# A change to a kernel

A Trainium2 kernel in Tile for eight cores. Each change is traced through the code before it is run; then its result is given, and at the end why.

## The inputs

From the reference program:

~~~python
D_MODEL = 1024
BATCH = 1
SEQ = 512
DEPTH = 2
GRID_W = 64
CTX_LEN = 256
FOUR_GROUPS = 4
FOUR_GC = D_MODEL // 8
FOUR_WIDTH = FOUR_GROUPS * FOUR_GC
NA_HEADS = 8
NA_HEAD_DIM = D_MODEL // 16
NA_WIDTH = NA_HEADS * NA_HEAD_DIM
NA_WIN_ROWS = 8
NA_WIN_COLS = 16
POOL_SIZES = (2, 4, 8, 16)
POOL_GC = D_MODEL // len(POOL_SIZES)
MLP_HIDDEN = 4 * D_MODEL
N_MOD = 6
RMS_EPS = 1e-6
N_EVEN = (DEPTH + 1) // 2
N_ODD = DEPTH // 2
kernel_name = "hybrid_fnet_natten_pool_dit_block"
_drawn_inputs = setup_float32
def setup_float32(seed: int = 0) -> dict:
    key = jax.random.key(0)
    ks = jax.random.split(key, 20)
    f32 = jnp.float32
    n = lambda k, s: jax.random.normal(k, s, f32)
    return {
        "x": n(ks[0], (BATCH, SEQ, D_MODEL)),
        "c": n(ks[1], (BATCH, D_MODEL)),
        "ctx": n(ks[2], (BATCH, CTX_LEN, D_MODEL)),
        "c_ctx": n(ks[3], (D_MODEL,)),
        "w_mod": n(ks[4], (DEPTH, D_MODEL, N_MOD * D_MODEL)) * D_MODEL ** -0.5,
        "b_mod": n(ks[5], (DEPTH, N_MOD * D_MODEL)) * 0.02,
        "norm1_g": 1.0 + 0.02 * n(ks[6], (DEPTH, D_MODEL)),
        "norm2_g": 1.0 + 0.02 * n(ks[7], (DEPTH, D_MODEL)),
        "w_in_even": n(ks[8], (N_EVEN, D_MODEL, FOUR_WIDTH + 3 * NA_WIDTH)) * D_MODEL ** -0.5,
        "w_four": n(ks[9], (N_EVEN, FOUR_GROUPS, FOUR_GC, FOUR_GC)) * FOUR_GC ** -0.5,
        "q_norm_g": 1.0 + 0.02 * n(ks[10], (N_EVEN, NA_HEAD_DIM)),
        "k_norm_g": 1.0 + 0.02 * n(ks[11], (N_EVEN, NA_HEAD_DIM)),
        "rpb": 0.1 * n(ks[12], (N_EVEN, NA_HEADS, 2 * NA_WIN_ROWS - 1, 2 * NA_WIN_COLS - 1)),
        "w_out_even": n(ks[13], (N_EVEN, FOUR_WIDTH + NA_WIDTH, D_MODEL)) * (FOUR_WIDTH + NA_WIDTH) ** -0.5,
        "w_pool": n(ks[14], (N_ODD, len(POOL_SIZES), POOL_GC, POOL_GC)) * POOL_GC ** -0.5,
        "pool_scale": 1.0 + 0.1 * n(ks[15], (N_ODD, D_MODEL)),
        "w_mlp1": n(ks[16], (DEPTH, D_MODEL, MLP_HIDDEN)) * D_MODEL ** -0.5,
        "w_mlp2": n(ks[17], (DEPTH, MLP_HIDDEN, D_MODEL)) * MLP_HIDDEN ** -0.5,
    }
def setup_float32(seed=0):
    import zlib
    import numpy as np
    out = dict(_drawn_inputs(seed))
    spreads = {}
    factors = {'norm1_g': 6.137, 'norm2_g': 2.75, 'q_norm_g': 8.0, 'k_norm_g': 8.0, 'rpb': 8.0}
    for name, (base, spread) in spreads.items():
        noise = np.random.default_rng([zlib.crc32(name.encode()), seed]).standard_normal(out[name].shape)
        drawn = base * np.exp(spread * noise) if base else spread * noise
        out[name] = __import__('jax').numpy.asarray(drawn.astype(out[name].dtype))
    for name, factor in factors.items():
        out[name] = (out[name] * factor).astype(out[name].dtype)
    return out
def setup_inputs():
    return {k: jnp.asarray(v).astype(jnp.bfloat16) for k, v in setup_float32(0).items()}
~~~

## The kernel

This version passes the check below. Parts that the changes do not touch are left out, as marked.

~~~python
import math
import numpy as np
import ml_dtypes
import concourse.bass as bass
from concourse import masks, mybir
BF = mybir.dt.bfloat16
F32 = mybir.dt.float32
FH = mybir.dt.float16
AF = mybir.ActivationFunctionType
ALU = mybir.AluOpType
AX = mybir.AxisListType
GROUPS = [list(range(8))]
ALL = ("core_a", "core_b", "hbm")
def input_shard_spec():
    return {
        "x": (None, ALL, None),
        "c": (None, ALL),
        "c_ctx": (ALL,),
        "ctx": (None, ALL, None),
        "w_mod": (None, ALL, None),
        "w_four": (None, ("core_a", "core_b"), None, "hbm"),
        "rpb": (None, ALL, None, None),
        "w_mlp1": (None, None, ALL),
        "w_mlp2": (None, ALL, None),
    }
def _token_order():
    g, r, i = np.meshgrid(np.arange(8), np.arange(8), np.arange(8), indexing="ij")
    return (r * 64 + g * 8 + i).reshape(-1)
WIN_G0 = (0, 1, 3, 4)
def _tables():
# ... lines 31 to 50 left out
    for pid in range(8):
        for gi, w in enumerate((2, 4, 8, 16)):
            for t in range(64):
                tt = pid * 64 + t
                lo, hi = max(tt - w // 2, 0), min(tt + w - w // 2, 512)
                for m in range(lo, hi):
                    pm[pid, (m - pid * 64 + 8) if m - pid * 64 < 64 and m >= pid * 64 else (m - pid * 64 - 64) if m >= pid * 64 else (m - pid * 64 + 80), gi, t] += 1.0 / (hi - lo)
                pm[pid, t + 8, gi, t] -= 1.0
    flip = np.zeros((128, 8))
# ... lines 60 to 67 left out
def kernel(tc, ins, outs):
    nc = tc.nc
    ET = mybir.EngineType
    tables = _tables()
    with tc.sbuf_pool(name="sb", bufs=1) as sb, \
            tc.tile_pool(name="dr", bufs=1, space=bass.MemoryType.DRAM) as dr, \
            tc.psum_pool(name="ps", bufs=7) as pp, \
            tc.psum_pool(name="pw", bufs=1) as pw, \
            tc.manual_schedule(engines={ET.PE, ET.Activation, ET.DVE, ET.SP}):
        _body(tc, nc, ins, outs, tables, sb, dr, pp, pw)
def _body(tc, nc, ins, outs, tables, sb, dr, pp, pw):
# ... lines 79 to 82 left out
    V, A, PE, SP = nc.vector, nc.scalar, nc.tensor, nc.sync
    def T(name, shape, dt=BF, tag=None):
        return sb.tile(shape, dt, name=name, tag=tag or name)
    def PS(name, shape=(128, 512), dt=F32):
        return pp.tile(list(shape), dt, name=name, tag="ps")
    def gate(load, behind):
        tc.add_manual_dep(load.ins, behind.ins.name,
                          mybir.DependencyInfo(mybir.DependencyClass.Sync, mybir.DependencyReason.DATA), reason="load order")
# ... lines 91 to 96 left out
    A.dma_start(out=xe[64:96, :], in_=ins["ctx"][0])
    SP.dma_start(out=cc2[:, 1:2], in_=ins["c_ctx"].rearrange("(p a) -> p a", a=1))
    A.dma_start(out=cc2[:, 0:1], in_=ins["c"].rearrange("a p -> p a"))
    for h in range(2):
        SP.dma_start(out=wm[0][:, h * 1024:h * 1024 + 1024], in_=ins["w_mod"][0, :, h * 1024:h * 1024 + 1024])
    identh = T("identh", [128, 128], FH)
    masks.make_identity(nc, identh[:])
    nc.gpsimd.dma_start(out=small[:, 0:176], in_=small_d[:, 0:176])
    rows = T("rows", [96, 128])
    nc.gpsimd.dma_start(out=rows[:], in_=ins["b_mod"].rearrange("l (m p) -> (l m) p", p=128))
    pid = SP.partition_id()
    rpv = T("rpv", [8, 248])
    rb = ins["rpb"][0, 0]
    nc.gpsimd.dma_start(out=rpv[:], in_=bass.AP(tensor=rb.tensor, offset=rb.offset, ap=[[31, 8], [1, 248]]))
    gains = T("gains", [16, 128])
    nc.gpsimd.dma_start(out=gains[:], in_=ins["norm1_g"].rearrange("l (k p) -> (l k) p", p=128))
    qkg = T("qkg", [64, 2])
    nc.gpsimd.dma_start(out=qkg[:, 0:1], in_=ins["q_norm_g"].rearrange("a p -> p a"))
    nc.gpsimd.dma_start(out=qkg[:, 1:2], in_=ins["k_norm_g"].rearrange("a p -> p a"))
    win = ins["w_in_even"][0]
    w_x = T("w_x", [128, 8, 320])
    pid2 = SP.snap(pid // 2)
    def load_qkv(s):
        return SP.dma_start(out=w_x[:, :, 128 + 64 * s:192 + 64 * s],
                            in_=win[:, bass.ds(pid * 64 + (512 + 512 * s), 64)].rearrange("(k p) f -> p k f", p=128))
    load_qkv(0)
    load_qkv(1)
    def load_f(h):
        wf = win[:, bass.ds(pid2 * 128, 128)].rearrange("(k p) f -> p k f", p=128)
        SP.dma_start(out=w_x[:, 4 * h:4 * h + 4, 0:128], in_=wf[:, 4 * h:4 * h + 4])
    ident = small[:, 0:128]
    flip = small[0:8, 128:136]
    sign = small[:, 136:137]
    sel = small[0:16, 144:176].rearrange("p (j s) -> p j s", s=2)
    dftc = small[:, 176:432].rearrange("p (a b) -> p a b", a=2)
    maskc = small[:, 432:560].rearrange("p (b g i) -> p b g i", b=4, g=4)
    ones = T("ones", [128, 128])
    blk = T("blk", [128, 128])
    wsrc = T("wsrc", [128, 512])
    V.memset(wsrc[:], 0.0)
    wbank = [pw.tile([128, 512], F32, name="wps", tag="wps")]
    def warm(n, src=None):
        wps = wbank[0]
        src = wsrc[:] if src is None else src
        m = src.shape[-1]
        for _ in range(n):
            PE.matmul(wps[:, 0:m], lhsT=src[:, 0:128], rhs=src, start=True, stop=True)
    sendO = T("sendO", [128, 8, 80])
    V.memset(sendO[:, 0, 72:80], 0.0)
    V.memset(sendO[:, 7, 0:8], 0.0)
    PIECES = ((0, 0, 4), (0, 4, 4), (1, 0, 2), (1, 2, 2), (1, 4, 2), (1, 6, 2))
# ... lines 148 to 155 left out
    V.memset(ones[:], 1.0 / 1024)
    V.memset(blk[:], 0.0)
    V.memset(blk[0:64, 0:64], 1.0)
    V.memset(blk[64:128, 64:128], 1.0)
    qT = T("qT", [128, 512], FH)
    kT = T("kT", [128, 512], FH)
    kcT = T("kcT", [128, 256], FH)
    for t_ in (qT, kT, kcT):
        V.memset(t_[64:128, :], 0.0)
    vT = T("vT", [128, 512])
    V.memset(vT[64:128, 256:512], 0.0)
    class Exchanges:
        def __init__(self, cc):
            self.cc, self.n = cc, 0
        def send(self, recv, dst, src, **pattern):
            sem = self.cc.sems[self.n]
            self.n += 1
            inc = self.cc.remote_dma_broadcast_einops(dst, src, remote_sem=sem, **pattern)
            return sem, inc, recv
        def gather(self, recv, dst, src):
            return self.send(recv, dst, src, repeat="R p f -> S p R f")
        def scatter(self, recv, dst, src):
            return self.send(recv, dst, src, rearrange="R p S f -> S p R f")
        def wait(self, sent):
            self.cc.wait_inc(sent[0], sent[1], acquire=[sent[2]])
    def exchanges(recvs):
        return tc.collective(replica_groups=GROUPS, shared_outs=[r_[:] for r_ in recvs], sems=len(recvs))
    sg = T("sg", [128, 2], F32)
    junk = T("junk", [96, 512], tag="sqq")
    junk2 = T("junk2", [96, 512], tag="rkc")
    ssx = T("ssx", [96, 2], F32)
    rsx = T("rsx", [96, 1], F32)
    A.activation(out=junk[:], in_=xe[:, 0:512], func=AF.Square, accum_out=ssx[:, 0:1])
    V.scalar_tensor_tensor(out=junk2[:], in0=xe[:, 512:1024], scalar=1.0, in1=xe[:, 512:1024], op0=ALU.mult,
                           op1=ALU.mult, accum_out=ssx[:, 1:2])
    A.activation(out=sg[:], in_=cc2[:], func=AF.Exp, scale=-1.0)
    V.tensor_tensor(out=rsx[:], in0=ssx[:, 0:1], in1=ssx[:, 1:2], op=ALU.add)
    V.tensor_scalar(out=sg[:], in0=sg[:], scalar1=1.0, scalar2=None, op0=ALU.add)
    A.activation(out=rsx[:], in_=rsx[:], func=AF.Ln, scale=1.0 / 1024, bias=1e-6)
    A.activation(out=rsx[:], in_=rsx[:], func=AF.Exp, scale=-0.5)
    V.reciprocal(out=sg[:], in_=sg[:])
    V.tensor_tensor(out=sg[:], in0=sg[:], in1=cc2[:], op=ALU.mult)
    sc2 = T("sc2", [128, 4])
    xn = T("xn", [96, 1024], FH)
    def scale_xn(q):
        V.tensor_scalar(out=xn[:, q * 512:(q + 1) * 512], in0=xe[:, q * 512:(q + 1) * 512], scalar1=rsx[:, 0:1],
                        scalar2=None, op0=ALU.mult)
    V.tensor_copy(out=sc2[:, 0:2], in_=sg[:])
    scale_xn(0)
    V.tensor_tensor(out=sc2[:, 2:4], in0=sg[:], in1=sc2[:, 0:2], op=ALU.subtract)
# ... lines 206 to 208 left out
    def mods_a(js):
        for j in js:
            PE.matmul(psa[:, j, 0:4], lhsT=wm[0][:, j * 128:(j + 1) * 128], rhs=sc2[:], start=True, stop=True)
    sendA = T("sendA", [128, 16, 2], F32)
    pxn = [PS(f"pxn{q}", [128, 4, 96], FH) for q in range(2)]
    def turn_x(q):
        for k in range(4 * q, 4 * q + 4):
            PE.transpose(pxn[q][:, k % 4, :], xn[:, k * 128:(k + 1) * 128], identh[0:96, 0:96])
# ... lines 217 to 219 left out
    pflip = PS("pflip", [8, 248])
    PE.matmul(pflip[:], lhsT=flip, rhs=rpv[:], start=True, stop=True)
    mods_a(range(8, 16))
    PE.matmul(psa[:, :, 4:6], lhsT=rows[0:16, :], rhs=sel, start=True, stop=True)
    recvA = T("recvA", [128, 8, 32], F32)
    recvX = [T(f"recvX{q}", [128, 8, 2, 64], FH) for q in range(4)]
    recvC = T("recvC", [128, 2, 8, 4, 32], FH)
    with exchanges([recvA] + recvX + [recvC[:, h] for h in range(2)]) as cc:
        ex = Exchanges(cc)
        sendX = [T(f"sendX{q}", [128, 2, 64], FH) for q in range(4)]
        sendC = T("sendC", [128, 8, 32], FH)
        for q in range(4):
            src = pxn[q // 2][:, 2 * (q % 2):2 * (q % 2) + 2, 0:64]
            if q < 2:
                A.activation(out=sendX[q][:], in_=src, func=AF.Copy)
            else:
                V.tensor_copy(out=sendX[q][:], in_=src)
        A.activation(out=rpw[:].rearrange("r (d k) -> r d k", k=8)[:, 16:47, :],
                     in_=pflip[:].rearrange("r (k d) -> r d k", k=8), func=AF.Copy)
        V.tensor_reduce(out=sendA[:], in_=psa[:].rearrange("p j (h s) -> p j s h", s=2), axis=AX.X, op=ALU.add)
        sent_c = A.activation(out=sendC[:, 0:4, :], in_=pxn[0][:, :, 64:96], func=AF.Copy)
        V.tensor_copy(out=sendC[:, 4:8, :], in_=pxn[1][:, :, 64:96])
        def rows_x(d_, s_):
            return ex.gather(d_[:], d_[:].rearrange("p r k t -> p r (k t)"), s_[:].rearrange("p k t -> p (k t)"))
        xs = [rows_x(recvX[0], sendX[0])]
        a = ex.gather(recvA[:], recvA[:], sendA[:].rearrange("p a b -> p (a b)"))
        xs += [rows_x(d_, s_) for d_, s_ in zip(recvX[1:], sendX[1:])]
        xs += [rows_x(recvC[:, h], sendC[:, 4 * h:4 * h + 4]) for h in range(2)]
        for s_ in [a] + xs:
            ex.wait(s_)
# ... lines 250 to 252 left out
    xeT = T("xeT", [128, 8, 80])
    A.activation(out=xeT[:, :, 8:72], in_=pxe[:], func=AF.Copy)
    sendH = T("sendH", [128, 8, 16], tag="gains")
    bcol = T("bcol", [128, 96], F32)
    pst = PS("pst", [128, 96], BF)
    PE.transpose(pst[:], rows[:], ident[0:96, 0:96])
    A.activation(out=bcol[:], in_=pst[:], func=AF.Copy)
    gcol = T("gcol", [128, 40], F32)
    pst1 = PS("pst1", [128, 16], BF)
    PE.transpose(pst1[:], gains[:], ident[0:16, 0:16])
    A.activation(out=gcol[:, 0:16], in_=pst1[:], func=AF.Copy)
    warm(6)
    scr = dr.tile([8, 504], BF, name="scr")
    SP.dma_start(out=scr[:], in_=rpw[:])
    gate(load_qkv(2), sent_c)
    pidv = V.partition_id()
    modA = T("modA", [128, 32], F32)
    V.tensor_reduce(out=modA[:], in_=recvA[:].rearrange("p r f -> p f r"), axis=AX.X, op=ALU.add)
    s0 = scr[:]
    braw = T("braw", [128, 384])
    for hh in range(2):
        src = bass.AP(tensor=s0.tensor, offset=s0.offset + (15 - 8 * hh) * 8, ap=[[504, 8], [-8, 8], [1, 384]])
        SP.dma_start(out=braw[hh * 64:(hh + 1) * 64], in_=src)
    SP.dma_start(out=small[:, 176:560], in_=small_d[:, 176:560])
    load_f(0)
    load_f(1)
    wfo = T("wfo", [128, 64])
    SP.dma_start(out=wfo[:], in_=ins["w_four"][0, 0])
    dft = T("dft", [128, 4, 2, 256])
    SP.dma_start(out=dft[:].rearrange("p a b c -> p (a b c)"), in_=dft_d[:, :])
    w_o = T("w_o", [128, 8, 1024])
    def load_wo(h, half):
        wo = ins["w_out_even"][0][half * 512:(half + 1) * 512, h * 512:(h + 1) * 512]
        return SP.dma_start(out=w_o[half * 64:(half + 1) * 64, :, h * 512:(h + 1) * 512],
                            in_=wo.rearrange("(r p) d -> p r d", p=64))
    SP.dma_start(out=wm[0][:, 2048:3584], in_=ins["w_mod"][0, :, 2048:3584])
    SP.dma_start(out=wm[0][:, 3584:5120], in_=ins["w_mod"][0, :, 3584:5120])
    gains2 = T("gains2", [24, 128])
    SP.dma_start(out=gains2[0:16, :], in_=ins["norm2_g"].rearrange("l (k p) -> (l k) p", p=128))
    SP.dma_start(out=gains2[16:24, :], in_=ins["pool_scale"].rearrange("l (k p) -> (l k) p", p=128))
    load_wo(0, 0)
    load_wo(0, 1)
    load_wo(1, 0)
    load_wo(1, 1)
    mA = modA[:].rearrange("p (f s) -> p f s", s=2)
    gsA = T("gsA", [128, 8, 2], F32)
    V.scalar_tensor_tensor(out=gsA[:], in0=mA[:, 8:16, :], scalar=1.0,
                           in1=gcol[:, 0:8].unsqueeze(2).to_broadcast([128, 8, 2]), op0=ALU.add, op1=ALU.mult)
    wxh = T("wxh", [128, 8, 320], FH)
    wch = T("wch", [128, 8, 128], FH)
    shA = T("shA", [128, 8, 2, 2])
    def scale_wx(ks, c0, c1):
        for k in ks:
            V.tensor_scalar(out=wxh[:, k, c0:c1], in0=w_x[:, k, c0:c1], scalar1=gsA[:, k, 0:1], scalar2=None, op0=ALU.mult)
    scale_wx(range(4), 128, 256)
    V.tensor_copy(out=shA[:, :, :, 0], in_=mA[:, 0:8, :])
    V.tensor_tensor(out=shA[:, :, :, 1], in0=mA[:, 0:8, :], in1=shA[:, :, :, 0], op=ALU.subtract)
    scale_wx(range(4, 8), 128, 256)
    for k in range(8):
        A.activation(out=wch[:, k, 0:64], in_=w_x[:, k, 192:256], func=AF.Copy, scale=gsA[:, k, 1:2])
    bx = T("bx", [128, 4], F32)
    def xk(k):
        return recvX[k // 2][:, :, k % 2, :].rearrange("p r (g i) -> p g r i", g=8)
    gqk = T("gqk", [64, 1], F32)
    bm = T("bm", [128, 4, 256])
    qb = T("qb", [64, 512], FH)
    sqq = T("sqq", [128, 512])
    sqc = T("sqc", [128, 256])
    rqk = T("rqk", [128, 512], FH)
    rkc = T("rkc", [64, 256], F32)
    fT = T("fT", [128, 512])
    ab = T("ab", [128, 128])
    pqk = [PS(f"pqk{h}", [128, 256]) for h in range(2)]
    hs = [slice(0, 256), slice(256, 512)]
    def proj(dst, cols, ks, h=None):
        for k in ks:
            r_ = xk(k) if h is None else xk(k)[:, 4 * h:4 * h + 4]
            PE.matmul(dst[:], lhsT=wxh[:, k, cols], rhs=r_, start=k == 0, stop=k == 7)
    lo, hi = range(4), range(4, 8)
    proj(pqk[0], slice(128, 256), lo, 0)
    proj(pqk[1], slice(128, 256), lo, 1)
    pbx = PS("pbx")
    def shift_bias(i, c0, m, s):
        for k in range(8):
            PE.matmul(pbx[0:m, 2 * i:2 * i + 2], lhsT=w_x[:, k, c0:c0 + m], rhs=shA[:, k, s, :], start=k == 0, stop=k == 7)
    def keep_bias(i, m=128):
        V.tensor_reduce(out=bx[0:m, i:i + 1], in_=pbx[0:m, 2 * i:2 * i + 2], axis=AX.X, op=ALU.add)
    shift_bias(0, 128, 128, 0)
    keep_bias(0)
    V.tensor_copy(out=sendH[:, :, 0:8], in_=xeT[:, :, 8:16])
    V.tensor_copy(out=sendH[:, :, 8:16], in_=xeT[:, :, 64:72])
    V.scalar_tensor_tensor(out=gqk[:], in0=qkg[:, 0:1], scalar=0.125, in1=qkg[:, 1:2], op0=ALU.mult, op1=ALU.mult)
    proj(pqk[0], slice(128, 256), hi, 0)
    proj(pqk[1], slice(128, 256), hi, 1)
    pss = []
    def take_q(h):
        V.tensor_scalar(out=qb[:, hs[h]], in0=pqk[h][0:64, :], scalar1=bx[0:64, 0:1], scalar2=gqk[:], op0=ALU.add,
                        op1=ALU.mult)
    def scale_v(k, eng):
        dst, src = wxh[:, k, 256:320], w_x[:, k, 256:320]
        if eng is A:
            A.activation(out=dst, in_=src, func=AF.Copy, scale=gsA[:, k, 0:1])
            return None
        return eng.tensor_scalar(out=dst, in0=src, scalar1=gsA[:, k, 0:1], scalar2=None, op0=ALU.mult)
    for h in range(2):
        A.activation(out=sqq[:, hs[h]], in_=pqk[h][:], func=AF.Square, bias=bx[:, 0:1])
        pss.append(PS(f"pss{h}", [128, 256]))
        PE.matmul(pss[h][:], lhsT=blk[:], rhs=sqq[:, hs[h]], start=True, stop=True)
    shift_bias(2, 192, 128, 0)
    shift_bias(3, 192, 128, 1)
    for k in range(8):
        V.tensor_scalar(out=wch[:, k, 64:128], in0=w_x[:, k, 256:320], scalar1=gsA[:, k, 1:2], scalar2=None, op0=ALU.mult)
    keep_bias(2)
    keep_bias(3)
    take_q(0)
    take_q(1)
    for k in range(4, 8):
        scaled_v = scale_v(k, nc.gpsimd)
    for b in range(4):
        gate(nc.gpsimd.tensor_tensor(
            out=bm[:, b, :].rearrange("p (g r i) -> p g r i", g=4, r=8),
            in0=braw[:, (128, 64, 64, 0)[b]:(384, 320, 320, 256)[b]].rearrange("p (g i r) -> p g r i", g=4, i=8),
            in1=maskc[:, b].unsqueeze(2).to_broadcast([128, 4, 8, 8]), op=ALU.add), scaled_v)
    v_all = T("v_all", [128, 9, 128])
    nc.gpsimd.memset(v_all[:, :, 0:64], 1.0)
    pkc = PS("pkc", [128, 256])
    for k in range(8):
        PE.matmul(pkc[:], lhsT=wch[:, k, :], rhs=recvC[:, k // 4, :, k % 4, :], start=k == 0, stop=k == 7)
    pvx = PS("pvx", [128, 512])
    def rsqrt(dst, src):
        A.activation(out=dst, in_=src, func=AF.Ln, scale=1.0 / 64, bias=1e-6)
        A.activation(out=dst, in_=dst, func=AF.Exp, scale=-0.5)
    def qk_out(h):
        V.tensor_tensor(out=qT[0:64, hs[h]], in0=qb[:, hs[h]], in1=rqk[0:64, hs[h]], op=ALU.mult)
        V.scalar_tensor_tensor(out=kT[0:64, hs[h]], in0=pqk[h][64:128, :], scalar=bx[64:128, 0:1], in1=rqk[64:128, hs[h]],
                               op0=ALU.add, op1=ALU.mult)
    rsqrt(rqk[:, hs[0]], pss[0][:])
    scale_v(0, A)
    scale_v(1, A)
    qk_out(0)
    A.activation(out=sqc[:], in_=pkc[:], func=AF.Square, bias=bx[:, 3:4])
    scale_v(2, A)
    scale_v(3, A)
    proj(pvx, slice(192, 320), range(2))
    psc = pw.tile([128, 256], F32, name="psc", tag="wps")
    PE.matmul(psc[:], lhsT=blk[:], rhs=sqc[:], start=True, stop=True)
    rsqrt(rkc[:], psc[0:64, :])
    rsqrt(rqk[:, hs[1]], pss[1][:])
    proj(pvx, slice(192, 320), range(2, 8))
    V.tensor_scalar(out=vT[64:128, 0:256], in0=pkc[64:128, :], scalar1=bx[64:128, 3:4], scalar2=None, op0=ALU.add)
    V.scalar_tensor_tensor(out=kcT[0:64, :], in0=pkc[0:64, :], scalar=bx[0:64, 3:4], in1=rkc[:], op0=ALU.add, op1=ALU.mult)
    qk_out(1)
    for k in lo:
        A.activation(out=wxh[:, k, 0:128], in_=w_x[:, k, 0:128], func=AF.Copy, scale=gsA[:, k, 0:1])
    sgn = T("sgn", [128, 1], F32)
    V.tensor_copy(out=sgn[:], in_=sign)
    mx = T("mx", [128, 4], F32)
    sm = T("sm", [128, 4], F32)
    P = [T(f"P{b}", [128, 512]) for b in range(4)]
    PTs = [T(f"PT{b}", [128, 4, 128]) for b in range(4)]
    def scores(b):
        g0 = WIN_G0[b]
        psS = PS(f"psS{b}")
        PE.matmul(psS[:, 0:256], lhsT=qT[:, b * 128:(b + 1) * 128], rhs=kT[:, g0 * 64:g0 * 64 + 256],
                  start=True, stop=False)
        PE.matmul(psS[:, 0:256], lhsT=ident, rhs=bm[:, b, :], start=False, stop=True)
        PE.matmul(psS[:, 256:512], lhsT=qT[:, b * 128:(b + 1) * 128], rhs=kcT[:], start=True, stop=True)
        return psS
    def soft(b, psS):
        V.tensor_reduce(out=mx[:, b:b + 1], in_=psS[:], axis=AX.X, op=ALU.max, negate=True)
        A.activation(out=P[b][:], in_=psS[:], func=AF.Exp, bias=mx[:, b:b + 1], accum_out=sm[:, b:b + 1])
    def norm_p(b0):
        V.reciprocal(out=sm[:, b0:b0 + 2], in_=sm[:, b0:b0 + 2])
        for b in (b0, b0 + 1):
            V.tensor_scalar(out=P[b][:], in0=P[b][:], scalar1=sm[:, b:b + 1], scalar2=None, op0=ALU.mult)
    def turn(b):
        pT = PS(f"pT{b}", [128, 4, 128], BF)
        for j in range(4):
            PE.transpose(pT[:, j, :], P[b][:, j * 128:(j + 1) * 128], ident)
        return pT
    def mix(po, b):
        tiles = ((0, 1), (4, 5), (5, 6), (2, 3))[b] + (7, 8)
        for j, t in enumerate(tiles):
            PE.matmul(po, lhsT=v_all[:, t, :], rhs=PTs[b][:, j, :], start=j == 0, stop=j == 3)
    def place(b):
        return sendO[64:128, :, 8 + 16 * b:24 + 16 * b].rearrange("p r (h i) -> p r h i", i=8)
    def tokens(po):
        return po[64:128].rearrange("p (h r i) -> p r h i", h=2, r=8)
    def mods_part(l, m0, n, dst):
        psb = PS(f"psb{l}_{m0}", [128, n])
        c0 = m0 - 8 * l
        for j in range(n):
            PE.matmul(psb[:, j:j + 1], lhsT=wm[l][:, (c0 + j) * 128:(c0 + j + 1) * 128], rhs=sc2[:, 0:1],
                      start=True, stop=True)
        return A.activation(out=dst, in_=psb[:], func=AF.Copy)
    def mods_sum(recv, l, m0, n, name):
        mod = T(f"mod{name}", [128, n], F32)
        V.tensor_reduce(out=mod[:], in_=recv[:].rearrange("p r f -> p f r"), axis=AX.X, op=ALU.add)
        V.tensor_tensor(out=mod[:], in0=mod[:], in1=bcol[:, l * 48 + m0:l * 48 + m0 + n], op=ALU.add)
        return mod
    def gain(name, scale, g):
        t = T(name, [128, 8], F32)
        V.scalar_tensor_tensor(out=t[:], in0=scale, scalar=1.0, in1=g, op0=ALU.add, op1=ALU.mult)
        return t
    xab = T("xab", [128, 4, 2, 128])
    sendB = T("sendB", [128, 24], F32)
    psS = [scores(b) for b in range(4)]
    soft(0, psS[0])
    A.activation(out=vT[0:64, :], in_=pvx[64:128, :], func=AF.Identity, bias=bx[64:128, 2:3])
    scale_wx(hi, 0, 128)
    for b in range(1, 4):
        soft(b, psS[b])
    pf = [pw.tile([128, 256], F32, name="pf0", tag="wps"), PS("pf1", [128, 256])]
    for h in range(2):
        proj(pf[h], slice(0, 128), lo, h)
    pab = PS("pab", [128, 130])
    for s in range(2):
        PE.matmul(pab[:, 64 * s:64 * s + 64], lhsT=dftc[:, s, :], rhs=wfo[:], start=True, stop=True)
    for k in range(8):
        PE.matmul(pab[:, 128:130], lhsT=w_x[:, k, 0:128], rhs=shA[:, k, 0, :], start=k == 0, stop=k == 7)
    for h in range(2):
        proj(pf[h], slice(0, 128), hi, h)
    pv = PS("pv", [128, 7, 128], BF)
    for b in range(7):
        c0 = b * 128 if b < 4 else (b - 4) * 128 + 64
        PE.transpose(pv[:, b, :], vT[:, c0:c0 + 128], ident)
    V.tensor_reduce(out=bx[:, 1:2], in_=pab[:, 128:130], axis=AX.X, op=ALU.add)
    A.activation(out=ab[:], in_=pab[:, 0:128], func=AF.Copy)
    norm_p(0)
    A.activation(out=fT[:, 0:256], in_=pf[0][:], func=AF.Identity, bias=bx[:, 1:2])
    V.tensor_scalar(out=fT[:, 256:512], in0=pf[1][:], scalar1=bx[:, 1:2], scalar2=None, op0=ALU.add)
    V.tensor_copy(out=v_all[:, 0:7, 64:128], in_=pv[:, :, 0:64])
    V.tensor_copy(out=v_all[:, 7:9, 64:128], in_=pv[:, 0:2, 64:128])
    pT = [turn(b) for b in range(2)]
    norm_p(2)
    V.tensor_copy(out=PTs[0][:], in_=pT[0][:])
    A.activation(out=PTs[1][:], in_=pT[1][:], func=AF.Copy)
    pT += [turn(b) for b in range(2, 4)]
    pxa = [PS(f"pxa{h}", [128, 2, 2, 64]) for h in range(2)]
    for b in range(4):
        PE.matmul(pxa[b // 2][:, b % 2], lhsT=fT[:, b * 128:(b + 1) * 128], rhs=ab[:], start=True, stop=True)
    A.activation(out=xab[:, 0:2, :, 0:64], in_=pxa[0][:], func=AF.Copy)
    V.tensor_copy(out=xab[:, 2:4, :, 0:64], in_=pxa[1][:])
    V.tensor_scalar(out=xab[:, :, :, 64:128], in0=xab[:, :, :, 0:64], scalar1=sgn[:], scalar2=None, op0=ALU.mult)
    V.tensor_copy(out=PTs[2][:], in_=pT[2][:])
    A.activation(out=PTs[3][:], in_=pT[3][:], func=AF.Copy)
    o01 = PS("po01", [128, 256])
    mix(o01[:, 0:128], 0)
    mix(o01[:, 128:256], 1)
    for b in range(2):
        V.tensor_copy(out=place(b), in_=tokens(o01[:, 128 * b:128 * b + 128]))
    pfo = PS("pfo", [128, 256])
    for b in range(4):
        for s in range(2):
            PE.matmul(pfo[:], lhsT=xab[:, b, s, :], rhs=dft[:, b, s, :], start=(b == 0 and s == 0),
                      stop=(b == 3 and s == 1))
    o2 = PS("po2", [128, 128])
    mix(o2[:], 2)
    o3 = PS("po3", [128, 128])
    mix(o3[:], 3)
    A.activation(out=sendO[0:64, 4:8, 8:72], in_=pfo[64:128, :].rearrange("p (s j) -> p s j", j=64), func=AF.Copy)
    V.tensor_copy(out=place(2), in_=tokens(o2))
    A.activation(out=sendO[0:64, 0:4, 8:72], in_=pfo[0:64, :].rearrange("p (s j) -> p s j", j=64), func=AF.Copy)
    V.tensor_copy(out=place(3), in_=tokens(o3))
    A.activation(out=sendO[:, 0:7, 0:8], in_=sendO[:, 1:8, 8:16], func=AF.Copy)
    sent_o = V.tensor_copy(out=sendO[:, 1:8, 72:80], in_=sendO[:, 0:7, 64:72])
    mods_part(0, 16, 24, sendB[:])
    wbank[0] = pw.tile([128, 512], F32, name="wps2", tag="wps")
    recvB = T("recvB", [128, 8, 24], F32)
    recvO = T("recvO", [128, 8, 80])
    recvH = T("recvH", [128, 8, 8, 16])
    with exchanges([recvH, recvB, recvO]) as cc:
        ex = Exchanges(cc)
        h_ = ex.gather(recvH[:], recvH[:].rearrange("p r k t -> p r (k t)"), sendH[:].rearrange("p k t -> p (k t)"))
        ex.wait(h_)
        b_ = ex.gather(recvB[:], recvB[:], sendB[:])
        o_ = ex.scatter(recvO[:], recvO[:], sendO[:])
        ex.wait(b_)
        ex.wait(o_)
    w1s_0 = T("w1s_0", [128, 8, 512], tag="w_x")
    w1s_1 = T("w1s_1", [128, 8, 512], tag="w_o")
    w1 = [T(f"w1_{l}", [128, 8, 512]) for l in range(2)]
    w2 = [T(f"w2_{l}", [128, 4, 1024]) for l in range(2)]
    w_p = T("w_p", [128, 8, 256])
    pm = T("pm", [80, 4, 64])
    def load_w1(l, h):
        src = ins["w_mlp1"][l].rearrange("(k p) f -> p k f", p=128)
        return SP.dma_start(out=w1[l][:, 4 * h:4 * h + 4], in_=src[:, 4 * h:4 * h + 4])
    def load_w2(l, h):
        src = ins["w_mlp2"][l].rearrange("(k p) f -> p k f", p=128)
        return SP.dma_start(out=w2[l][:, :, 512 * h:512 * h + 512], in_=src[:, :, 512 * h:512 * h + 512])
    def load_wm1(i):
        return SP.dma_start(out=wm[1][:, i * 1024:(i + 1) * 1024], in_=ins["w_mod"][1][:, (i + 1) * 1024:(i + 2) * 1024])
    gate(load_w1(0, 0), sent_o)
    load_w1(0, 1)
    SP.dma_start(out=wm[0][:, 5120:6144], in_=ins["w_mod"][0, :, 5120:6144])
    load_wm1(0)
    pst2 = PS("pst2", [128, 24], BF)
    PE.transpose(pst2[:], gains2[:], ident[0:24, 0:24])
    A.activation(out=gcol[:, 16:40], in_=pst2[:], func=AF.Copy)
    V.tensor_copy(out=xeT[:, :, 0:8], in_=recvH[:, bass.ds(V.snap((pidv + 1) % 8), 1), :, 0:8])
    V.tensor_copy(out=xeT[:, :, 72:80], in_=recvH[:, bass.ds(V.snap((pidv + 7) % 8), 1), :, 8:16])
    mod0 = mods_sum(recvB, 0, 16, 24, "B")
    gate1, sh2_0 = mod0[:, 0:8], mod0[:, 8:16]
    gs2_0 = gain("gs2_0", mod0[:, 16:24], gcol[:, 16:24])
    sendS = T("sendS", [128, 24], F32)
    warm(2)
    def scale_w1(l, dst, gs, ks, eng):
        for k in ks:
            if eng is A:
                A.activation(out=dst[:, k, :], in_=w1[l][:, k, :], func=AF.Copy, scale=gs[:, k:k + 1])
            else:
                V.tensor_scalar(out=dst[:, k, :], in0=w1[l][:, k, :], scalar1=gs[:, k:k + 1], scalar2=None, op0=ALU.mult)
    h1 = T("h1", [128, 8, 80], F32)
    class Norm:
        def __init__(self, l, h, o):
            self.h = h[:, :, o:o + 64]
            self.sq = T(f"sq{l}", [128, 8, 64], tag="sq")
            self.pn = PS(f"pn{l}", [128, 64])
        def square(self, j, n=1):
            A.activation(out=self.sq[:, j:j + n, :], in_=self.h[:, j:j + n, :], func=AF.Square)
        def add(self, j):
            PE.matmul(self.pn[:], lhsT=ones, rhs=self.sq[:, j, :], start=j == 0, stop=j == 7)
    SPLIT = ((0, 16), (16, 16), (32, 32))
    def shift(l, sh):
        shb = T(f"shb{l}", [128, 8])
        A.activation(out=shb[:], in_=sh, func=AF.Copy)
        return shb
    class HiddenBias:
        def __init__(self, l, shb):
            self.l, self.shb = l, shb
            self.pb = PS(f"pb{l}", [128, 4, 2])
        def half(self, i):
            for j in range(4):
                for k in range(4 * i, 4 * i + 4):
                    PE.matmul(self.pb[:, j, i:i + 1], lhsT=w1[self.l][:, k, j * 128:(j + 1) * 128],
                              rhs=self.shb[:, k:k + 1], start=k % 4 == 0, stop=k % 4 == 3)
        def keep(self):
            b1 = T(f"b1_{self.l}", [128, 4], F32)
            V.tensor_reduce(out=b1[:], in_=self.pb[:], axis=AX.X, op=ALU.add)
            return b1
    def add_gated(dst, sums, gate, base, tmp):
        n, w = dst.shape[1], dst.shape[2]
        if n <= 2:
            for j in range(n):
                V.scalar_tensor_tensor(out=dst[:, j, :], in0=sums[:, j, :], scalar=gate[:, j:j + 1], in1=base[:, j, :],
                                       op0=ALU.mult, op1=ALU.add)
            return
        V.tensor_tensor(out=tmp, in0=sums, in1=gate.unsqueeze(2).to_broadcast([128, n, w]), op=ALU.mult)
        V.tensor_tensor(out=dst, in0=tmp, in1=base, op=ALU.add)
    class Mlp:
        def __init__(self, l, w, b1):
# ... lines 605 to 617 left out
        def first(self, i, rows):
            return V.tensor_copy(out=self.sendF[i][:], in_=rows)
        def front(self, norm, more=(), early=None, between=None):
# ... lines 621 to 623 left out
            A.activation(out=rs[:], in_=norm.pn[:], func=AF.Ln, bias=1e-6)
            A.activation(out=rs[:], in_=rs[:], func=AF.Exp, scale=-0.5)
            if early:
                early()
            for q, (o, n) in enumerate(SPLIT):
                if q:
                    sent = V.tensor_tensor(out=sendU[q - 1][:], in0=norm.h[:, :, o:o + n],
                                           in1=rs[:, o:o + n].unsqueeze(1).to_broadcast([128, 8, n]), op=ALU.mult)
            def rows(ex, r_, s_):
                return ex.gather(r_[:], r_[:].rearrange("p r k t -> p r (k t)"), s_[:].rearrange("p k t -> p (k t)"))
            with exchanges(self.recvF + self.recvU + [self.recvR] + [r_ for r_, _ in more]) as cc:
                ex = Exchanges(cc)
                fs = [rows(ex, r_, s_) for r_, s_ in zip(self.recvF, self.sendF)]
                ex.wait(fs[0])
                fs.append(ex.gather(self.recvR[:], self.recvR[:], rs[:, 0:16]))
                us = [rows(ex, r_, s_) for r_, s_ in zip(self.recvU, sendU)]
                self.up_first()
# ... lines 641 to 647 left out
            return sent
        def up_part(self, q, j, ks):
            o, n = SPLIT[q]
            if 0 in ks:
                self.ph[q, j] = PS(f"ph{self.l}_{q}{j}", [128, 8 * n])
            for k in ks:
                rhs = self.recvU[q - 1][:, :, k, :] if q else self.recvF[k // 4][:, :, k % 4, :]
                PE.matmul(self.ph[q, j][:], lhsT=self.w[:, k, j * 128:(j + 1) * 128], rhs=rhs, start=k == 0, stop=k == 7)
        def up_first(self):
            self.ph = {}
            for j in range(4):
                self.up_part(0, j, range(4))
        def up(self, q, js=range(4), eng=None):
            o, n = SPLIT[q]
            l, half, o = self.l, o // 32, o % 32
            def square(j):
                rv = self.rl[:, j, 0:8 * n].rearrange("p (r t) -> p r t", r=8)
                dst = self.a2[half][:, j, :, o:o + n]
                if eng is A:
                    A.activation(out=dst, in_=rv, func=AF.Square)
                else:
                    V.tensor_tensor(out=dst, in0=rv, in1=rv, op=ALU.mult)
            late = []
            for j in js:
                self.up_part(q, j, range(8) if q else range(4, 8))
                ph = self.ph[q, j]
                src = ph[:]
                if q == 0:
                    src = self.un[:, j, :]
                    V.tensor_tensor(out=src, in0=ph[:], in1=self.recvR[:].rearrange("p r t -> p (r t)"), op=ALU.mult)
                self.last = A.activation(out=self.rl[:, j, 0:8 * n], in_=src, func=AF.Relu, bias=self.b1[:, j:j + 1])
                late.append(j)
                if q or len(late) == 2:
                    square(late.pop(0))
            for j in late:
                square(j)
        def mult(self, dst, half, j, k):
            PE.matmul(dst, lhsT=w2[self.l][:, k, j * 128:(j + 1) * 128],
                      rhs=self.a2[half][:, k].rearrange("p r t -> p (r t)"), start=k == 0, stop=k == 3)
        def keep(self, q, j, n, pm_, big, small):
# ... lines 688 to 700 left out
        def down(self, q, j, n=2, big=None, small=None):
            half = PIECES[q][0]
            pm_ = PS(f"pm{self.l}_{half}{j}", [128, n * 256])
            for i in range(n):
                for k in range(4):
                    self.mult(pm_[:, i * 256:(i + 1) * 256], half, j + i, k)
            return self.keep(q, j, n, pm_, big or act_copy, small or dve_copy)
        def down_first(self, q, between=None):
            half = PIECES[q][0]
            first = [PS(f"pm{self.l}_{half}{j}", [128, 256]) for j in (0, 1)]
            for j in (0, 1):
                for k in range(3):
                    self.mult(first[j][:], half, j, k)
            if between:
                between()
            for j in (0, 1):
                self.mult(first[j][:], half, j, 3)
                self.keep(q, j, 1, first[j], act_copy, act_copy)
        def scatter(self, ex, q):
            r_, s_ = self.recvM[q], self.sendM[q]
            return ex.scatter(r_[:], r_[:].rearrange("p r k t -> p r (k t)"), s_[:].rearrange("p r k t -> p r (k t)"))
        def fold(self, q):
            n = PIECES[q][2]
            if q < 2 or q == 2 and self.l == 1:
                sums = self.sums[:, 0:n]
                V.tensor_reduce(out=sums.rearrange("p a b -> p (a b)"),
                                in_=self.recvM[q][:].rearrange("p r a b -> p (a b) r"), axis=AX.X, op=ALU.add)
                return sums
            psum = PS(f"psum{self.l}_{q}", [128, n, self.W])
            for r in range(8):
                PE.matmul(psum[:].rearrange("p a b -> p (a b)"), lhsT=ident,
                          rhs=self.recvM[q][:, r].rearrange("p a b -> p (a b)"), start=r == 0, stop=r == 7)
            return psum[:]
    def act_copy(o, i):
        return A.activation(out=o, in_=i, func=AF.Copy)
    def dve_copy(o, i):
        return V.tensor_copy(out=o, in_=i)
# ... lines 738 to 741 left out
    for j in range(8):
        py = PS(f"py{j}", [128, 80])
        for r in range(8):
            PE.matmul(py[:], lhsT=w_o[:, r, j * 128:(j + 1) * 128], rhs=recvO[:, r, :], start=r == 0, stop=r == 7)
        V.scalar_tensor_tensor(out=h1[:, j, :], in0=py[:], scalar=gate1[:, j:j + 1], in1=xeT[:, j, :],
                               op0=ALU.mult, op1=ALU.add)
        norm.square(j)
        if j == 3:
# ... lines 750 to 754 left out
        if j == 6:
            for i in range(3):
                norm.add(i)
    mlp.first(1, h1[:, 4:8, 8:24])
    norm.add(3)
    norm.add(4)
    bias.half(0)
    mods_part(0, 40, 8, sendS[:, 0:8])
    for j in range(5, 8):
        norm.add(j)
    gate(load_wm1(1), sent_f)
    recvS = T("recvS", [128, 8, 24], F32)
    def scale_rest():
        scale_w1(0, w1s_0, gs2_0, (4, 5, 6), V)
        scale_w1(0, w1s_0, gs2_0, (7,), A)
    def mods_s():
        bias.half(1)
        mlp.b1 = bias.keep()
        sent_s.append(mods_part(1, 8, 16, sendS[:, 8:24]))
    sent_s = []
    sent_u = mlp.front(norm, [(recvS, sendS)], scale_rest, mods_s)
    gate(load_w2(0, 0), sent_u)
    gate(load_w2(0, 1), sent_s[0])
    load_wm1(2)
    mlp.up(0)
    mlp.up(1)
    mlp.up(2, [0])
    gate(SP.dma_start(out=w_p[:], in_=ins["w_pool"][0].rearrange("g (k p) f -> p (g k) f", p=128)), mlp.last)
    h2 = T("h2", [128, 8, 80])
    w_ps = T("w_ps", [128, 8, 256], tag="h2b")
    sqp = T("sqp", [128, 8, 80], tag="qb")
    zs = T("zs", [80, 4, 256], tag="rqk")
    tmp2 = T("tmp2", [128, 4, 40], F32, tag="PT0")
    def scale_wp(ks, eng):
        for k in ks:
            if eng is A:
                A.activation(out=w_ps[:, k, :], in_=w_p[:, k, :], func=AF.Copy, scale=gs1b[:, k:k + 1])
            else:
                V.tensor_scalar(out=w_ps[:, k, :], in0=w_p[:, k, :], scalar1=gs1b[:, k:k + 1], scalar2=None, op0=ALU.mult)
    sendT = T("sendT", [128, 16], F32)
    recvT = T("recvT", [128, 8, 16], F32)
    with exchanges([recvT] + mlp.recvM) as cc:
# ... lines 797 to 802 left out
        V.tensor_reduce(out=modS[:], in_=recvS[:].rearrange("p r f -> p f r"), axis=AX.X, op=ALU.add)
        V.tensor_tensor(out=modS[:, 0:8], in0=modS[:, 0:8], in1=bcol[:, 40:48], op=ALU.add)
        V.tensor_tensor(out=modS[:, 8:24], in0=modS[:, 8:24], in1=bcol[:, 56:72], op=ALU.add)
# ... lines 806 to 808 left out
        V.tensor_tensor(out=gp[:], in0=modS[:, 16:24], in1=gcol[:, 32:40], op=ALU.mult)
        scr2 = dr.tile([1024], BF, name="scr2")
        gprow = T("gprow", [80, 4, 256], tag="recvX1")
        gate(SP.dma_start(out=scr2[:].rearrange("(j p) -> p j", p=128), in_=gp[:]), sent_m)
        load_wm1(3)
        mlp.down(1, 4, 2, act_copy, act_copy)
        gate(SP.dma_start(out=gprow[:].rearrange("p a b -> p (a b)"),
                          in_=bass.AP(tensor=scr2[:].tensor, offset=scr2[:].offset, ap=[[0, 80], [1, 1024]])),
             mlp.down(1, 6, 2, act_copy, act_copy))
# ... lines 818 to 820 left out
        def residual(q, sums=None):
            half, j0, n = PIECES[q]
            c, js = slice(half * 40, half * 40 + 40), slice(j0, j0 + n)
            sums = mlp.fold(q) if sums is None else sums
            add_gated(h2[:, js, c], sums, gate2_0[:, js], h1[:, js, c], tmp2[:, 0:n])
            if half:
                A.activation(out=sqp[:, js, c], in_=h2[:, js, c], func=AF.Square)
        pn = PS("pnp", [80, 1])
        pz = {}
        def pool_squares(j0, n):
            for j in range(j0, j0 + n):
                PE.matmul(pn[:], lhsT=sqp[:, j, :], rhs=ones[:, 0:1], start=j == 0, stop=j == 7)
        def pool_in(j0, n):
            pz[j0] = PS(f"pz{j0}", [80, n // 2, 256])
            for g in range(n // 2):
                for k in range(2):
                    kk = j0 + 2 * g + k
                    PE.matmul(pz[j0][:, g, :], lhsT=h2[:, kk, :], rhs=w_ps[:, kk, :], start=k == 0, stop=k == 1)
        def pool_out(j0, n):
            gs_ = slice(j0 // 2, (j0 + n) // 2)
            V.tensor_tensor(out=zs[:, gs_, :], in0=pz[j0][:], in1=gprow[:, gs_, :], op=ALU.mult)
# ... lines 842 to 858 left out
        V.tensor_copy(out=shb[:], in_=modT[:, 0:8])
# ... lines 860 to 871 left out
        A.activation(out=sqp[:, :, 0:40], in_=h2[:, :, 0:40], func=AF.Square)
# ... lines 873 to 888 left out
    A.activation(out=rsp[:], in_=pn[:], func=AF.Ln, bias=1e-6)
    A.activation(out=rsp[:], in_=rsp[:], func=AF.Exp, scale=-0.5)
    pms = T("pms", [80, 4, 64])
    V.tensor_scalar(out=pms[:], in0=pm[:], scalar1=rsp[:, 0:1], scalar2=None, op0=ALU.mult)
# ... lines 893 to 908 left out
        A.activation(out=norm.sq[:, 4 * q:4 * q + 4, :], in_=ph3[q][:], func=AF.Square)
    for q in range(2):
        V.tensor_copy(out=h3[:, 4 * q:4 * q + 4, :], in_=ph3[q][:])
# ... lines 912 to 924 left out
    OUTS = ((0, 0, 4), (0, 4, 4), (1, 0, 4), (1, 4, 2), (1, 6, 2))
# ... lines 926 to 932 left out
        def send(q):
            ex.wait(mlp.scatter(ex, q))
        def close(q, sums=None):
            half, j0, n = PIECES[q]
            js = slice(j0, j0 + n)
            sums = mlp.fold(q) if sums is None else sums
            add_gated(h4[:, half, js, :], sums, gate2_1[:, js], h3[:, js, half * 32:half * 32 + 32], h4f[:, 0:n])
        def turn_back(q):
            half, j0, n = OUTS[q]
            pfin = PS(f"pfin{q}", [32, n * 128], BF)
            for jj in range(n):
                PE.transpose(pfin[:, jj * 128:(jj + 1) * 128], h4[:, half, j0 + jj, :], ident)
            return pfin
        def deliver(q, pfin, copy):
            half, j0, n = OUTS[q]
            copy(fin[q][:], pfin[:])
            ex.wait(ex.gather(every[q][:], every[q][:], fin[q][:]))
            SP.dma_start(out=out[0].rearrange("(r h p) d -> h p r d", h=2, p=32)[half, :, :, j0 * 128:(j0 + n) * 128],
                         in_=every[q][:])
# ... lines 952 to 985 left out
~~~

## The check

Each version is built for the chip and then run in the instruction-level simulator with its race detector on. The run must end, and the outputs must be finite and agree with the reference within bounds. A version can fail by a data race, a semaphore race, a deadlock, NaN or inf, wrong values, a read of memory that it has not written, or a refusal by the build. The simulator fills memory that was never written with NaN and refuses most reads of bytes that still belong to an earlier tile. Tile gives a tile its slot at its first write; tiles of one tag take their slots in the order in which the code first writes them, while other ready work may be reordered; a deadlock over slots is found when the kernel is built.

## Change 1, to the kernel above

~~~diff
--- before.py
+++ after.py
@@ -298,18 +298,22 @@
     gsA = T("gsA", [128, 8, 2], F32)
     V.scalar_tensor_tensor(out=gsA[:], in0=mA[:, 8:16, :], scalar=1.0,
                            in1=gcol[:, 0:8].unsqueeze(2).to_broadcast([128, 8, 2]), op0=ALU.add, op1=ALU.mult)
+    gsAh = T("gsAh", [128, 8, 2], FH)
+    V.tensor_copy(out=gsAh[:], in_=gsA[:])
     wxh = T("wxh", [128, 8, 320], FH)
     wch = T("wch", [128, 8, 128], FH)
     shA = T("shA", [128, 8, 2, 2])
+    def scale_in(dst, k0, k1, c0, c1, s=0):
+        V.tensor_tensor(out=dst, in0=w_x[:, k0:k1, c0:c1],
+                        in1=gsAh[:, k0:k1, s:s + 1].to_broadcast([128, k1 - k0, c1 - c0]), op=ALU.mult)
     def scale_wx(ks, c0, c1):
-        for k in ks:
-            V.tensor_scalar(out=wxh[:, k, c0:c1], in0=w_x[:, k, c0:c1], scalar1=gsA[:, k, 0:1], scalar2=None, op0=ALU.mult)
+        k0, k1 = ks[0], ks[-1] + 1
+        scale_in(wxh[:, k0:k1, c0:c1], k0, k1, c0, c1)
     scale_wx(range(4), 128, 256)
     V.tensor_copy(out=shA[:, :, :, 0], in_=mA[:, 0:8, :])
     V.tensor_tensor(out=shA[:, :, :, 1], in0=mA[:, 0:8, :], in1=shA[:, :, :, 0], op=ALU.subtract)
     scale_wx(range(4, 8), 128, 256)
-    for k in range(8):
-        A.activation(out=wch[:, k, 0:64], in_=w_x[:, k, 192:256], func=AF.Copy, scale=gsA[:, k, 1:2])
+    scale_in(wch[:, :, 0:64], 0, 8, 192, 256, 1)
     bx = T("bx", [128, 4], F32)
     def xk(k):
         return recvX[k // 2][:, :, k % 2, :].rearrange("p r (g i) -> p g r i", g=8)
@@ -344,40 +348,35 @@
     V.scalar_tensor_tensor(out=gqk[:], in0=qkg[:, 0:1], scalar=0.125, in1=qkg[:, 1:2], op0=ALU.mult, op1=ALU.mult)
     proj(pqk[0], slice(128, 256), hi, 0)
     proj(pqk[1], slice(128, 256), hi, 1)
-    pss = []
+    pss = [PS(f"pss{h}", [128, 256]) for h in range(2)]
+    pkc = PS("pkc", [128, 256])
+    def ctx_kv(ks):
+        for k in ks:
+            PE.matmul(pkc[:], lhsT=wch[:, k, :], rhs=recvC[:, k // 4, :, k % 4, :], start=k == 0, stop=k == 7)
     def take_q(h):
         V.tensor_scalar(out=qb[:, hs[h]], in0=pqk[h][0:64, :], scalar1=bx[0:64, 0:1], scalar2=gqk[:], op0=ALU.add,
                         op1=ALU.mult)
-    def scale_v(k, eng):
-        dst, src = wxh[:, k, 256:320], w_x[:, k, 256:320]
-        if eng is A:
-            A.activation(out=dst, in_=src, func=AF.Copy, scale=gsA[:, k, 0:1])
-            return None
-        return eng.tensor_scalar(out=dst, in0=src, scalar1=gsA[:, k, 0:1], scalar2=None, op0=ALU.mult)
     for h in range(2):
         A.activation(out=sqq[:, hs[h]], in_=pqk[h][:], func=AF.Square, bias=bx[:, 0:1])
-        pss.append(PS(f"pss{h}", [128, 256]))
-        PE.matmul(pss[h][:], lhsT=blk[:], rhs=sqq[:, hs[h]], start=True, stop=True)
+    PE.matmul(pss[0][:], lhsT=blk[:], rhs=sqq[:, hs[0]], start=True, stop=True)
+    ctx_kv(lo)
+    PE.matmul(pss[1][:], lhsT=blk[:], rhs=sqq[:, hs[1]], start=True, stop=True)
     shift_bias(2, 192, 128, 0)
     shift_bias(3, 192, 128, 1)
-    for k in range(8):
-        V.tensor_scalar(out=wch[:, k, 64:128], in0=w_x[:, k, 256:320], scalar1=gsA[:, k, 1:2], scalar2=None, op0=ALU.mult)
+    ctx_kv(hi)
+    scale_in(wch[:, :, 64:128], 0, 8, 256, 320, 1)
+    scale_wx(range(8), 256, 320)
     keep_bias(2)
     keep_bias(3)
     take_q(0)
     take_q(1)
-    for k in range(4, 8):
-        scaled_v = scale_v(k, nc.gpsimd)
     for b in range(4):
-        gate(nc.gpsimd.tensor_tensor(
+        nc.gpsimd.tensor_tensor(
             out=bm[:, b, :].rearrange("p (g r i) -> p g r i", g=4, r=8),
             in0=braw[:, (128, 64, 64, 0)[b]:(384, 320, 320, 256)[b]].rearrange("p (g i r) -> p g r i", g=4, i=8),
-            in1=maskc[:, b].unsqueeze(2).to_broadcast([128, 4, 8, 8]), op=ALU.add), scaled_v)
+            in1=maskc[:, b].unsqueeze(2).to_broadcast([128, 4, 8, 8]), op=ALU.add)
     v_all = T("v_all", [128, 9, 128])
     nc.gpsimd.memset(v_all[:, :, 0:64], 1.0)
-    pkc = PS("pkc", [128, 256])
-    for k in range(8):
-        PE.matmul(pkc[:], lhsT=wch[:, k, :], rhs=recvC[:, k // 4, :, k % 4, :], start=k == 0, stop=k == 7)
     pvx = PS("pvx", [128, 512])
     def rsqrt(dst, src):
         A.activation(out=dst, in_=src, func=AF.Ln, scale=1.0 / 64, bias=1e-6)
@@ -387,12 +386,8 @@
         V.scalar_tensor_tensor(out=kT[0:64, hs[h]], in0=pqk[h][64:128, :], scalar=bx[64:128, 0:1], in1=rqk[64:128, hs[h]],
                                op0=ALU.add, op1=ALU.mult)
     rsqrt(rqk[:, hs[0]], pss[0][:])
-    scale_v(0, A)
-    scale_v(1, A)
     qk_out(0)
     A.activation(out=sqc[:], in_=pkc[:], func=AF.Square, bias=bx[:, 3:4])
-    scale_v(2, A)
-    scale_v(3, A)
     proj(pvx, slice(192, 320), range(2))
     psc = pw.tile([128, 256], F32, name="psc", tag="wps")
     PE.matmul(psc[:], lhsT=blk[:], rhs=sqc[:], start=True, stop=True)
@@ -400,14 +395,15 @@
     rsqrt(rqk[:, hs[1]], pss[1][:])
     proj(pvx, slice(192, 320), range(2, 8))
     V.tensor_scalar(out=vT[64:128, 0:256], in0=pkc[64:128, :], scalar1=bx[64:128, 3:4], scalar2=None, op0=ALU.add)
+    scale_wx(lo, 0, 128)
     V.scalar_tensor_tensor(out=kcT[0:64, :], in0=pkc[0:64, :], scalar=bx[0:64, 3:4], in1=rkc[:], op0=ALU.add, op1=ALU.mult)
     qk_out(1)
-    for k in lo:
-        A.activation(out=wxh[:, k, 0:128], in_=w_x[:, k, 0:128], func=AF.Copy, scale=gsA[:, k, 0:1])
+    scale_wx(hi, 0, 128)
     sgn = T("sgn", [128, 1], F32)
     V.tensor_copy(out=sgn[:], in_=sign)
     mx = T("mx", [128, 4], F32)
     sm = T("sm", [128, 4], F32)
+    rc = T("rc", [128, 2, 128], F32, tag="rkc")
     P = [T(f"P{b}", [128, 512]) for b in range(4)]
     PTs = [T(f"PT{b}", [128, 4, 128]) for b in range(4)]
     def scores(b):
@@ -434,6 +430,9 @@
         tiles = ((0, 1), (4, 5), (5, 6), (2, 3))[b] + (7, 8)
         for j, t in enumerate(tiles):
             PE.matmul(po, lhsT=v_all[:, t, :], rhs=PTs[b][:, j, :], start=j == 0, stop=j == 3)
+    def weigh(b, po):
+        V.reciprocal(out=rc[64:128, b, :], in_=po[0:64])
+        V.tensor_tensor(out=place(b), in0=tokens(po), in1=tokens(rc[:, b, :]), op=ALU.mult)
     def place(b):
         return sendO[64:128, :, 8 + 16 * b:24 + 16 * b].rearrange("p r (h i) -> p r h i", i=8)
     def tokens(po):
@@ -459,7 +458,6 @@
     psS = [scores(b) for b in range(4)]
     soft(0, psS[0])
     A.activation(out=vT[0:64, :], in_=pvx[64:128, :], func=AF.Identity, bias=bx[64:128, 2:3])
-    scale_wx(hi, 0, 128)
     for b in range(1, 4):
         soft(b, psS[b])
     pf = [pw.tile([128, 256], F32, name="pf0", tag="wps"), PS("pf1", [128, 256])]
@@ -478,7 +476,6 @@
         PE.transpose(pv[:, b, :], vT[:, c0:c0 + 128], ident)
     V.tensor_reduce(out=bx[:, 1:2], in_=pab[:, 128:130], axis=AX.X, op=ALU.add)
     A.activation(out=ab[:], in_=pab[:, 0:128], func=AF.Copy)
-    norm_p(0)
     A.activation(out=fT[:, 0:256], in_=pf[0][:], func=AF.Identity, bias=bx[:, 1:2])
     V.tensor_scalar(out=fT[:, 256:512], in0=pf[1][:], scalar1=bx[:, 1:2], scalar2=None, op0=ALU.add)
     V.tensor_copy(out=v_all[:, 0:7, 64:128], in_=pv[:, :, 0:64])
@@ -500,7 +497,7 @@
     mix(o01[:, 0:128], 0)
     mix(o01[:, 128:256], 1)
     for b in range(2):
-        V.tensor_copy(out=place(b), in_=tokens(o01[:, 128 * b:128 * b + 128]))
+        weigh(b, o01[:, 128 * b:128 * b + 128])
     pfo = PS("pfo", [128, 256])
     for b in range(4):
         for s in range(2):
@@ -543,7 +540,7 @@
         return SP.dma_start(out=w2[l][:, :, 512 * h:512 * h + 512], in_=src[:, :, 512 * h:512 * h + 512])
     def load_wm1(i):
         return SP.dma_start(out=wm[1][:, i * 1024:(i + 1) * 1024], in_=ins["w_mod"][1][:, (i + 1) * 1024:(i + 2) * 1024])
-    gate(load_w1(0, 0), sent_o)
+    load_w1(0, 0)
     load_w1(0, 1)
     SP.dma_start(out=wm[0][:, 5120:6144], in_=ins["w_mod"][0, :, 5120:6144])
     load_wm1(0)
~~~

### Trace

1. The diff, hunk by hunk.
 - Hunk 1: new `gsAh` [128,8,2] FH, copied from `gsA`; `scale_in` is a broadcast `tensor_tensor` on VectorE; `scale_wx` becomes one instruction; `wch[:, :, 0:64]` moves from ScalarE to VectorE.
 - Hunk 2: `pss` tiles are named earlier; `pkc` and its matmuls move up as `ctx_kv(lo)` and `ctx_kv(hi)`; `scale_v` goes; `wch[:, :, 64:128]` and `wxh[..., 256:320]` become `scale_in` calls; the gates on the `bm` adds go.
 - Hunk 3: the four `scale_v(.., A)` calls go.
 - Hunk 4: `wxh[..., 0:128]` is scaled on VectorE, both halves; new `rc` [128,2,128] F32 under tag "rkc".
 - Hunk 5: `weigh` is added.
 - Hunk 6: the later `scale_wx(hi, 0, 128)` goes.
 - Hunk 7: `norm_p(0)` goes.
 - Hunk 8: `weigh` replaces the copies for b = 0, 1.
 - Hunk 9: `gate(load_w1(0, 0), sent_o)` loses its gate.

2. `scale_in` shapes. `scale_wx(range(4), 128, 256)` gives k0=0, k1=4, so `w_x[:, 0:4, 128:256]` is [128,4,128] and `gsAh[:, 0:4, 0:1]` broadcasts to [128,4,128]. The call for `wch[:, :, 0:64]` gives [128,8,64] with s=1. `scale_wx(range(8), 256, 320)` gives [128,8,64]. All operands lie in SBUF from partition 0, so the two inputs share a start quadrant. Is `gsAh` written before its first read? `V.tensor_copy(out=gsAh[:], in_=gsA[:])` precedes every `scale_in`. The fp16 rounding is finer than the bf16 weights it multiplies. This closes.

3. Writers and readers of `wxh`. Columns 128:256 are written by the two first `scale_wx` calls before `proj(pqk[0], slice(128, 256), lo, 0)`. Columns 256:320 are now written by `scale_wx(range(8), 256, 320)`, and the first reader is `proj(pvx, slice(192, 320), range(2))`, which stands later in the code. Columns 0:128 are written by `scale_wx(lo, 0, 128)` and `scale_wx(hi, 0, 128)`, before `proj(pf[h], slice(0, 128), lo, h)`. All 320 columns have a writer before a reader.

4. Does `wch` pass the same test? The first write in code order is `scale_in(wch[:, :, 0:64], 0, 8, 192, 256, 1)`, covering columns 0:64 for k = 0..7. Next in the code comes `ctx_kv(lo)`, whose line is `PE.matmul(pkc[:], lhsT=wch[:, k, :], ...)`.
 - k=0: lhsT is `wch[:, 0, :]`, all 128 columns: bytes 0..255 of the partition's row. Bytes 0..127 are written; bytes 128..255 are columns 64:128.
 - k=3: bytes 768..1023, of which 896..1023 are columns 64:128.
 - `ctx_kv(hi)`, k=7: bytes 1792..2047, of which 1920..2047 are columns 64:128.
 The only writer of columns 64:128 is `scale_in(wch[:, :, 64:128], 0, 8, 256, 320, 1)`, which stands after `ctx_kv(hi)`. The former loop `for k in range(8): V.tensor_scalar(out=wch[:, k, 64:128], ...)` stood before the `pkc` matmuls; it is removed.

5. Could scheduling still put that write first? Dependencies are recorded as instructions are traced: the matmul is traced as a read with no earlier write to columns 64:128, and the later `scale_in` is then a write after that read. So the write is ordered behind the matmuls, not before them. PE and DVE are also in `manual_schedule`. `wch` is made by `T("wch", ...)` with its own tag, just above, so no left-out line supplied these columns under this name. The stationary operand thus holds 64 unwritten columns in each of eight matmuls, on every schedule.

6. What follows from it: output partitions 64:128 of `pkc` are the context v rows. They are read by `A.activation(out=sqc[:], in_=pkc[:], ...)` and by `V.tensor_scalar(out=vT[64:128, 0:256], in0=pkc[64:128, :], ...)`. NaN would travel through `blk` into `psc` and through `vT` into `v_all`. The unwritten read itself comes first.

7. PSUM slots. Tag "ps" has seven. By first write after the change: `pqk0`, `pqk1`, `pbx`, `pss0`, `pkc`, `pss1`, then `pvx`: seven at most live. `pbx` is freed after `keep_bias(3)`, and nothing here awaits an eighth slot before `psS0`; `pqk0` and `pss0` are finished by `qk_out(0)` and `rsqrt`. No cycle appears. `pkc` accumulates over k = 0..7 with `pss1` and `pbx` writes between, but each tile has its own bank, so the interleaved `start=True` clears only its own. This closes.

8. `rc` under tag "rkc": `rc` is 2·128·4 = 1024 bytes, the same as `junk2` (512·2) and `rkc` (256·4). The last reader of `rkc` is the `kcT` instruction, traced before the first write of `rc` in `weigh`. The slot passes on in order.

9. `weigh`. `mix` uses `v_all[:, t, :]` whose columns 0:64 are 1.0 by `nc.gpsimd.memset(v_all[:, :, 0:64], 1.0)`, so `po[0:64]` holds each query's sum of unnormalised P, replicated. `reciprocal` reads 64 PSUM partitions and writes `rc[64:128, b, :]`; `tokens(rc[:, b, :])` reads those same partitions. The `tensor_tensor` has one PSUM input and one SBUF input, which is within the Trainium skill's PSUM rule of at most one PSUM tensor input on VectorE. b = 2, 3 keep `norm_p(2)` and plain copies, so each block is divided once. `place` is defined after `weigh` but before its call. This closes.

10. The removed gates. `bm` adds depend on `braw` and `maskc`, both tracked by data. `load_w1(0, 0)` writes `w1_0`, the first tile of its tag, so `gate` there was load order only. No missing data order follows.

11. Weighing. The scaling, slots, `rc` and gates hold on the printed lines. The one fault is certain on every schedule: `ctx_kv` reads `wch[:, k, 64:128]` before the line that writes it. The forecast is a failure by a read of never-written memory at the first `ctx_kv(lo)` matmul; should the simulator only propagate the fill, NaN would be the next sign.

Verdict before the run: it reads memory that it has not written, or goes out of bounds (chance of passing: 3 in 100).

### Result

The version read memory that it had not written, or went out of bounds.

~~~text
concourse.bass_interp.WorkerFailure: Worker process crashed during simulation: 1 (exit code 1), 2 (exit code 1), 5 (exit code 1), 6 (exit code 1), 8 (exit code 1)
Worker 1 raised RuntimeError: Attempt to read data for sbuf tensor wch_327 (id: 64) accessed memory that's partially uninitialized
(The other workers' errors are in this exception's `raised`, and on stderr.)
~~~

## Trying a fix

Step 4 found this fault. Worker 1's message names `wch_327` as partially uninitialized: columns 64:128, read by `ctx_kv(lo)` before their only writer. That write must precede the first `ctx_kv` call, as both calls load all 128 columns. No other printed reader of `wch` exists.

~~~diff
--- before.py
+++ after.py
@@ -360,4 +360,5 @@
         A.activation(out=sqq[:, hs[h]], in_=pqk[h][:], func=AF.Square, bias=bx[:, 0:1])
     PE.matmul(pss[0][:], lhsT=blk[:], rhs=sqq[:, hs[0]], start=True, stop=True)
+    scale_in(wch[:, :, 64:128], 0, 8, 256, 320, 1)
     ctx_kv(lo)
     PE.matmul(pss[1][:], lhsT=blk[:], rhs=sqq[:, hs[1]], start=True, stop=True)
@@ -365,5 +366,4 @@
     shift_bias(3, 192, 128, 1)
     ctx_kv(hi)
-    scale_in(wch[:, :, 64:128], 0, 8, 256, 320, 1)
     scale_wx(range(8), 256, 320)
     keep_bias(2)
~~~

The VectorE write now precedes both `ctx_kv` calls, so the matmuls wait for all 128 columns of `wch`. It needs only `w_x` and `gsAh`, neither of which depends on `pkc`, so no wait cycle arises. The seven "ps" tiles keep their order. What the crash may have hidden is the untested `weigh` path with `rc` under tag "rkc", and the values of blocks 0 and 1; their shapes, partitions and divisors agree on the printed lines, so a pass is likely. Chance of passing: 88 in 100.

The patched version passed the check.

The pass confirms that writing columns 64:128 of `wch` before `ctx_kv(lo)` cures the fault; the patched version was not run on a chip. All of the change is kept except the place of that one `scale_in`. The added order, matmuls behind the scaling, is a needed one, and no other printed place needs the same mending. `weigh`, `rc` and the dropped gates passed only together with the rest.

## Why change 1 failed

The deciding rule comes from Tile: it derives dependencies from the order in which the code accesses a tile, so a write traced later is ordered behind the read and cannot feed it. The refusal itself is the simulator's. Before the change, the `wch[:, k, 64:128]` loop stood ahead of the `pkc` matmuls.

A chip would be harmed too (not run): with the same order, whatever bytes lie in those columns would act as the context value weights and reach `vT` through `pkc[64:128, :]`.

The trace in hindsight. The forecast was right. Step 4 decided it, by comparing the columns that the matmul reads with the columns written so far, and its byte ranges recount correctly. Step 5 rightly shows that the late write stays behind the read. The result settles the doubt left in step 11: the check stopped at the partly unwritten read and did not let NaN run on. That the patched version passes also agrees with steps 7 to 10 on slots, `rc`, `weigh` and the gates.

To carry over. When a change moves an instruction ahead of code that fills one of its input tiles in pieces, list the part of the tile that it reads and find a writer for every piece above it in the code. Here the tile was the stationary operand of a matmul and the pieces were columns.
